# A change to a kernel

A Trainium2 kernel in raw Bass. Each change is traced through the code before it is run; then its result is given, and at the end why.

## The inputs

From the reference program:

~~~python
D_MODEL = 1024
BATCH = 1
SEQ = 512
DEPTH = 2
HEAD_DIM = 64
N_Q_HEADS = 8
N_KV_HEADS = 2
ATTN_WIDTH = N_Q_HEADS * HEAD_DIM
KV_WIDTH = N_KV_HEADS * HEAD_DIM
LRU_HEADS = 4
LRU_WIDTH = LRU_HEADS * HEAD_DIM
CONV_GROUPS = 4
CONV_WIDTH = CONV_GROUPS * HEAD_DIM
MIX_WIDTH = ATTN_WIDTH + LRU_WIDTH + CONV_WIDTH
IN_SPLITS = (ATTN_WIDTH, KV_WIDTH, KV_WIDTH, LRU_WIDTH, LRU_WIDTH, CONV_WIDTH, CONV_WIDTH, CONV_WIDTH)
IN_PROJ_WIDTH = sum(IN_SPLITS)
WINDOW = 128
BLOCK = 128
LRU_CONV_K = 4
SHORT_CONV_K = 3
LRU_C = 8.0
D_FF = ((8 * D_MODEL // 3 + 127) // 128) * 128
N_SUBLAYERS = 3
N_MOD = 3 * N_SUBLAYERS
EPS = 1e-6
NEG_INF = -1e30
GRID_W = 64
CTX_LEN = 256
N_MIXERS = 4
QBLOCK = 128
ROPE_BASE = 10000.0
LN_EPS = 1e-5
RMS_EPS = 1e-6
NEG_INF_2 = -1e30
DEEPNORM_ALPHA = (2.0 * DEPTH) ** 0.25
DEEPNORM_BETA = (8.0 * DEPTH) ** -0.25
MLA_HEADS = 16
MLA_NOPE_DIM = 64
MLA_ROPE_DIM = 32
MLA_V_DIM = 64
MLA_Q_LORA = 384
MLA_KV_LORA = 256
NA_HEADS = 16
NA_ROWS = 8
def setup_inputs(seed=0):
    out = dict(first_inputs(seed))
    for name, value in second_inputs(seed + 1).items():
        if name != "x":
            out[name + "_2"] = value
    return out
def setup_inputs(seed=0):
    import zlib
    import numpy as np
    out = dict(_drawn_inputs(seed))
    spreads = {}
    factors = {'attn_sinks': 2.971,
     'lru_gate_a_b': 8.0,
     'lru_gate_x_b': 8.0,
     'g_final': 2.831,
     'ctx_2': 5.454,
     'ada_b_2': 8.0,
     'ffn_conv_b_2': 37.583,
     'mla_q_norm_2': 8.0,
     'mla_kv_norm_2': 8.0,
     'mla_w_qb_2': 4.497,
     'na_rpb_2': 64.0}
    for name, (base, spread) in spreads.items():
        noise = np.random.default_rng([zlib.crc32(name.encode()), seed]).standard_normal(out[name].shape)
        drawn = base * np.exp(spread * noise) if base else spread * noise
        out[name] = jnp.asarray(drawn.astype(out[name].dtype))
    for name, factor in factors.items():
        out[name] = (out[name] * factor).astype(out[name].dtype)
    return out
~~~

## The kernel

This version passes the check below. Parts that the changes do not touch are left out, as marked.

~~~python
import numpy as np
import concourse.bass as bass
from concourse import mybir
F32 = mybir.dt.float32
F32R = mybir.dt.float32r
ACT = mybir.ActivationFunctionType
ALU = mybir.AluOpType
AX_X = mybir.AxisListType.X
ds = bass.ds
P = 128
D = 1024
S = 512
C = 256
KD = D // P
DEPTH = 2
FF = 2816
FC = FF // P
# ... lines 18 to 25 left out
NQ, HD = 8, 64
EPS_RMS, EPS_LN = 1e-6, 1e-5
ALPHA = (2.0 * DEPTH) ** 0.25
NEG = -1e30
# ... lines 30 to 32 left out
PER = 4
LQ, LKV, NOPE, ROPE = 384, 256, 64, 32
DQ = NOPE + ROPE
GRID, NA_ROWS, NA_COLS, QC, KC_ = 64, 8, 16, 16, 32
ROWS = S // GRID
WIDE = QC + KC_
BAND = [min(max(j * QC - NA_COLS // 2, 0), GRID - KC_) for j in range(GRID // QC)]
class Counts:
    def __init__(self):
        self.at = {}
# ... lines 43 to 49 left out
        self.eng, self.sem, self.n = eng, sem, 0
    def step(self, ins):
        ins.then_inc(self.sem, 1)
        self.n = self.n + 1
        return self.n
    def wait(self, value):
        self.eng.wait_ge(self.sem, value)
    def link(self, ins):
        self.wait(self.step(ins))
# ... lines 59 to 101 left out
    wp = weight_panels(w)
    return dict(kind="gu", iters=n // 2, shapes=[(KD, 2 * P)] * 2, n=n, wait_h=norm_first, gemv=gemv, conv=conv, k0=k0, N=N, ctx=ctx,
                dma=lambda i, j: [(None, wp[:, :, ds((j if conv is None else 1 - j) * FF + k0 * P + (i * 2 if j else i) * (P if j else 2 * P), 2 * P)])],
                totals=dict(g_read=n // 2, product=n // 2, hid_hi=n // 2, hid_lo=n // 2,
                            g_affine=n // 2 if conv is not None else 0, g_conv=n // 2 if conv is not None else 0,
                            u_affine=n // 2 if conv is not None else 0))
SUMS = {None: {}, "ln": {}, "square": dict(squared=KD, square_summed=1), "mean": dict(mean_summed=1)}
# ... lines 109 to 112 left out
    return dict(squared=KD - n, pre_summed=1)
def dn_step(w, half, gate, gemv, N=S, ctx=False, sums=None):
    k0, nk = HALVES[half]
    wp = weight_panels(w)
    return dict(kind="dn", iters=KD // 2, shapes=[(nk, P)] * 2, nk=nk, gate=gate, gemv=gemv, N=N, ctx=ctx, sums=sums,
                dma=lambda i, j: [(None, wp[:, k0:k0 + nk, ds(j * P + i * (2 * P), P)])],
                totals=dict(down0=KD // 2, down1=KD // 2, **(squares_before_tail(1) if sums == "square" else SUMS[sums])))
def proj_step(dma, gate, gemvs=(), ctx_gate=None, sums=None, order=tuple(range(KD))):
    return dict(kind="proj", iters=2, shapes=[(KD, 2 * P)] * 2, gate=gate, gemvs=list(gemvs), ctx_gate=ctx_gate, sums=sums, order=order, N=S, ctx=False,
                dma=dma, totals=dict(proj0=2, proj1=2, **(squares_before_tail(2) if sums == "square" else SUMS[sums])))
# ... lines 123 to 162 left out
    wp = weight_panels(a["mla_w_in_2"][0])
# ... lines 164 to 168 left out
    return dict(kind="mla_in", iters=1, shapes=[(KD, hi - lo) for lo, hi in spans] + [(KD, P)],
                dma=dma,
                totals=dict(low_out=4, low_sq=5, low_sum=2, low_dev=2, low_full=5, low_hi=5, low_lo=5,
                            pe_rot=1, pe_key=1, rope_in=48))
# ... lines 173 to 183 left out
    return dict(kind="mla", iters=n, shapes=[(3, PER * DQ), (2, PER * P)], dma=dma,
                totals=dict(fill_made=11 * n, fill_out=11 * n, q_rot=n,
                            s_made=pairs * n, s_max=units * n, s_exp=units * n, s_shared=units * n,
                            turned0=units * n, turned1=units * n, copied0=units * n, copied1=units * n,
                            s_weighted=pairs * n, s_kept=PER * n))
# ... lines 189 to 199 left out
    return dict(kind="na", iters=1, shapes=[(KD, 2 * P)] * len(NA_PANELS), dma=dma,
                totals=dict(fill_made=na_made(32), fill_out=33, bias_in0=PER // 2 * n * 16 * ROWS, bias_in1=PER // 2 * n * 16 * ROWS,
                            bias_made=2 * NA_ALL, na_mask=16, band_in=n * 16 * 4 * ROWS, s_biased=NA_ALL,
                            s_made=NA_ALL, s_max=NA_ALL, s_exp=NA_ALL, turned0=NA_ALL, turned1=NA_ALL,
                            copied0=NA_ALL, copied1=NA_ALL, s_weighted=NA_ALL, s_shared=NA_ALL, s_kept=KD, h_hi=KD, h_ready=KD))
# ... lines 205 to 228 left out
        tot.update(deviation=1)
    if mode == "ln_x":
        tot.update(centred=KD)
# ... lines 232 to 236 left out
        tot.update(x_new=KD)
    if mode in ("rms_h", "mod_h") or then:
        tot.update(h_full=KD, h_hi=KD, h_ready=KD)
    return dict(kind="norm", mode=mode, A=A, B=B, N=N, ctx=ctx, dst=dst, then=then, fused=fused, totals=tot)
# ... lines 241 to 244 left out
        tot.update(half_used=1, half_added=1, squared=2 * n, square_summed=2)
    if g is not None:
        tot.update(x_new=KD)
    return dict(kind="rms", then=then, tail=tail, mods=mods, g=g, totals=tot)
# ... lines 249 to 252 left out
        tot.update(ctx_used=1)
    return dict(kind="ln", tail=tail, A=A, B=B, then=then, totals=tot)
def end_step(tail, A, B):
    return dict(kind="end", tail=tail, A=A, B=B,
                totals=dict(half_used=1, half_added=1, mean_summed=2, centred=2 * KD, squared=2 * KD, square_summed=2, deviation=2, r_made=2, r_spread=2,
                            x_scaled=2 * KD, x_new=2 * KD, o_tr=4, o_out=4))
def mods_step(need, lo, hi, plus=(), half=()):
    return dict(kind="mods", need=need, spans=[(lo, hi, lo)] if isinstance(lo, int) else lo, plus=plus, half=half, totals={})
def plan_block1(a, col):
# ... lines 262 to 264 left out
    for l in range(DEPTH):
# ... lines 266 to 269 left out
        before = steps[-1] if l else None
# ... lines 271 to 274 left out
        if l == 0:
            steps += [dict(kind="context", totals=dict(hc_tr=KD, hc_in=KD))]
        steps += [
                  gu_step(w_gu[0], 1, False, free[2]),
# ... lines 279 to 285 stand in the diff
                  dn_step(w_dn[1], 0, m(8), free[1]),
                  gu_step(w_gu[1], 1, False, free[2]),
                  ]
        if l == DEPTH - 1:
# ... lines 290 to 309 stand in the diff
    wp = weight_panels(w)
    heads = w[0:512, :].rearrange("(g i d) n -> d g i n", g=2, d=HD)
    def dma(i, j):
        c = ds(j * 2 * P + i * (4 * P), 2 * P)
        return [(("k", 4, 8, 0, P), wp[:, 4:8, c]),
                (("k", 0, 4, 0, HD), heads[:, 0, :, c]),
                (("k", 0, 4, HD, P), heads[:, 1, :, c])]
    return dma
def build(nc, a, out):
    rows = vector_rows(a)
    col, at = {}, 0
# ... lines 321 to 329 left out
    for st in PLAN:
# ... lines 331 to 344 left out
    for st, following in zip(streams, streams[1:] + [None]):
        st["following"] = following
    for before, st in zip(PLAN, PLAN[1:]):
        st["pre"] = before if before["kind"] in ("rms", "ln") else None
    totals = Counts()
    for st in PLAN:
# ... lines 351 to 355 left out
    def sb(name, shape, dt=F32, at=None):
        size = 4 * int(np.prod(shape[1:]))
        off = place[0] if at is None else at
        if at is None:
            place[0] += -(-size // 32) * 32
        assert base + off + size <= nc.sbuf_usable_end, (name, base + off + size, nc.sbuf_usable_end)
        return nc.alloc_sbuf_tensor_at(name, shape, dt, offset=base + off)
# ... lines 363 to 366 left out
    h_hi = sb("h_hi", [P, KD * S], F32R)
    h_lo = sb("h_lo", [P, KD * S], F32R)
    raw = sb("raw", [P, 2, 2048])
    w_hi = sb("w_hi", [P, 2, 2048], F32R)
    w_lo = sb("w_lo", [P, 2, 2048], F32R)
    g_raw_at = place[0]
# ... lines 373 to 377 left out
    tmp = place[0]
# ... lines 379 to 387 left out
    ident = sb("ident", [P, P])
# ... lines 389 to 397 left out
    mq = sb("mq", [P, 4, S], at=hid)
    mk = sb("mk", [P, S], at=hid + 8192)
    mv = sb("mv", [P, 4, P], at=hid + 10240)
    lx = sb("lx", [P, 2, S], at=hid + 12288)
    lg = sb("lg", [P, 2, S], at=hid + 16384)
    sbt = sb("sbt", [P, 2, S], at=hid + 20480)
    sct = sb("sct", [P, 2, S], at=hid + 24576)
    sxt = sb("sxt", [P, 2, S], at=hid + 28672)
    alibi = sb("alibi", [P, NQ, 2 * P], at=hid + 32768)
# ... lines 407 to 413 stand in the diff
    lt = sb("lt", [P, 2, S], at=tmp + 12288)
    gate_w = sb("gate_w", [P, 2, 2, P], at=spare + 8192)
    small = sb("small", [P, 256], at=spare + 10240)
    sinks = small[:, 0:NQ]
    lsp = small[:, 16:16 + 4 * 2]
    sm = lambda k, n=4: small[:, 32 + 4 * k:32 + 4 * k + n]
# ... lines 420 to 465 left out
    ps_all = nc.alloc_psum_tensor("ps_all", [P, 8, S], F32)
    ps_g, ps_u, ps_d = ps_all[:, 0:2, :], ps_all[:, 2:4, :], ps_all[:, 4:6, :]
# ... lines 468 to 471 left out
    ln_stats = ps_all[:, 5, :], ps_all[:, 7, :]
    ps_mod, ps_s = ps_all[:, 6, :], ps_all[:, 7, :]
    names = sorted(set(totals.at) | {"raw_in0", "raw_in1", "w_split_hi", "w_split_lo", "panel_used",
                                     "gemv_in0", "gemv_in1", "gemv_done", "gemv_reduced", "rows_in", "const_in", "x_rows_in", "c_rows_in",
# ... lines 476 to 481 stand in the diff
        return slice(k * S + h * HT, k * S + (h + 1) * HT)
    def tail_name(t):
        return {"dn": "down", "proj": "proj"}[t["kind"]]
# ... lines 485 to 492 left out
    def w_view(t, slot, shape):
        nk, n = shape
        return t[:, slot, 0:nk * n].rearrange("p (k n) -> p k n", n=n)
    def ahead(st, i, j, last):
        per = len(st["shapes"])
        if j + 2 < per:
            return st, i, j + 2
        if not last:
            return st, i + 1, j + 2 - per
        f = st["following"]
        return (f, 0, j + 2 - per) if f is not None else None
# ... lines 504 to 556 left out
        for st in PLAN:
# ... lines 558 to 579 left out
                            sp.wait_ge(sem["gates_i"], b["gates_i"])
                        sp.dma_start(gate_w[q:q + HD, m, h // 2, q:q + HD], a[name][l, h]).then_inc(sem["misc_in"], 16)
# ... lines 582 to 605 left out
                    sp.wait_ge(sem["fill_out"], b["fill_out"] + (8 * i + 4 if i else 3))
# ... lines 607 to 667 left out
    def _(pool):
# ... lines 669 to 672 left out
        pool.memset(gate_w[:, :, :, :], 0.0).then_inc(sem["consts"], 1)
        pool.memset(table[:, :, :], 0.0).then_inc(sem["table_zero"], 1)
        def split_lo(target):
# ... lines 676 to 678 left out
            if in_parts(st):
                pool.wait_ge(sem["w_part_hi"], number(st, i, j) + 1 - ctx_first)
                nc.gpsimd.tensor_tensor(part_view(w_lo, st, j, 0), part_view(raw, st, j, 0), part_view(w_hi, st, j, 0).bitcast(F32), ALU.subtract).then_inc(sem["w_part_lo"], 1)
                pool.wait_ge(sem["w_split_hi"], number(st, i, j) + 1)
                nc.gpsimd.tensor_tensor(part_view(w_lo, st, j, 1), part_view(raw, st, j, 1), part_view(w_hi, st, j, 1).bitcast(F32), ALU.subtract).then_inc(sem["w_split_lo"], 1)
# ... lines 684 to 686 left out
            nc.gpsimd.tensor_tensor(v(w_lo), v(raw), v(w_hi).bitcast(F32), ALU.subtract).then_inc(sem["w_split_lo"], 1)
        def h_low(b, n, k, N, full, to):
            hi, lo = to
            pool.wait_ge(sem["h_hi"], b["h_hi"] + n + 1)
            nc.gpsimd.tensor_tensor(lo[:, k * N:(k + 1) * N], full, hi[:, k * N:(k + 1) * N].bitcast(F32),
                                    ALU.subtract).then_inc(sem["h_ready"], 1)
        split_lo((streams[0], 0, 0))
        split_lo((streams[0], 0, 1))
        for st in PLAN:
            b = st["base"]
            if st.get("inside"):
                continue
            if st["kind"] == "norm" and "h_ready" in st["totals"]:
# ... lines 700 to 712 stand in the diff
                if st["ctx"]:
                    for k in range(KD):
                        h_low(b, KD + k, k, C, o_ctx[:, k, :], (oc_hi, oc_lo))
# ... lines 716 to 721 left out
            elif st["kind"] == "na":
                pool.wait_ge(sem["na_mask"], 16)
                def made(u):
                    i, m = u // NA_N, u % NA_N
                    pair, j = m // 4, m % 4
                    if j == 0:
                        pool.wait_ge(sem[f"bias_in{pair}"], b[f"bias_in{pair}"] + (i + 1) * (2 * 16 * ROWS))
# ... lines 729 to 770 left out
        def high(n):
            h, k = n // KD, n % KD
            act.wait_ge(sem["h_full"], b["h_full"] + n + 1)
            c0 = st["then"][1] + k
            nc.scalar.activation(h_hi[:, half(k, h)], scaled[:, n % 2, :], ACT.Identity, bias=modc[:, c0:c0 + 1]).then_inc(sem["h_hi"], 1)
# ... lines 776 to 801 left out
        def high(n):
            h, k = n // KD, n % KD
            act.wait_ge(sem["h_full"], b["h_full"] + n + 1)
            nc.scalar.activation(h_hi[:, half(k, h)], scaled[:, n % 2, :], ACT.Identity, bias=lbs_col[:, k:k + 1]).then_inc(sem["h_hi"], 1)
        def keep(h):
            nc.scalar.activation(r_sb[:, h * HT:(h + 1) * HT], ln_stats[h][:, 0:HT], ACT.Copy).then_inc(sem["r_kept"], 1)
# ... lines 808 to 823 left out
    def end_act(st, b, act):
        square_of = squares.rearrange("p k n -> p (k n)")
        c_b = st["B"]
        def square(n):
# ... lines 828 to 830 left out
        def deviation(h):
            act.wait_ge(sem["square_summed"], b["square_summed"] + h + 1)
            nc.scalar.activation(dev_col[:, 2 * h:2 * h + 2], ln_stats[h][:, 0:2], ACT.Sqrt, bias=eps[:, 1:2]).then_inc(sem["deviation"], 1)
        def shifted(n):
            h, k = n // KD, n % KD
            act.wait_ge(sem["x_scaled"], b["x_scaled"] + n + 1)
            nc.scalar.activation(x[:, half(k, h)], x[:, half(k, h)], ACT.Identity, bias=colv[:, c_b + k:c_b + k + 1]).then_inc(sem["x_new"], 1)
        def rows_out(t):
            act.wait_ge(sem["o_tr"], b["o_tr"] + t + 1)
            nc.scalar.activation(x_out[:, t, :].rearrange("p (c n) -> p c n", c=2), ps_all[:, row_banks[t]:row_banks[t] + 2, :], ACT.Copy).then_inc(sem["o_out"], 1)
# ... lines 841 to 852 left out
            shifted(n)
        rows_out(2)
# ... lines 855 to 901 stand in the diff
            nm, es, su = (sm(q * 6 + t) for t in (1, 2, 3))
            nc.scalar.activation(es, nm, ACT.Exp, bias=sinks_col(h))
# ... lines 904 to 934 stand in the diff
            return nc.scalar.activation(low[:, k, 0:C], cbank[:, c * C:(c + 1) * C], ACT.Copy)
        places = [[(0, ps_g[:, 0, :], 0), (1, ps_g[:, 1, :], 1)], [(2, ps_u[:, 0, :], 0), (3, ps_u[:, 1, :], 1)], [(4, ps_g[:, 0, :], 0)]]
        def square(k0, k1):
# ... lines 938 to 941 left out
        def deviation(n):
            act.wait_ge(sem["low_sum"], b["low_sum"] + n + 1)
            pair = ((ps_g[:, 1, :], ps_s[:, 0:C]), (ps_u[:, 1, :], ps_mod[:, 0:C]))[n]
# ... lines 945 to 947 left out
        for j in range(3):
            act.wait_ge(sem["panel_used"], st["p0"] + j + 1)
# ... lines 950 to 955 left out
        act.wait_ge(sem["panel_used"], st["p0"] + 4)
        act.wait_ge(sem["rope_in"], 48)
        nc.scalar.activation(low_pe[:, C:T], ps_u[:, 0, :], ACT.Copy)
        nc.scalar.activation(low_pe[:, 0:C], ps_d[:, 1, 0:C], ACT.Copy).then_inc(sem["low_out"], 1)
# ... lines 960 to 965 left out
        nc.scalar.activation(kr[:, 0:C], low_pe[:, 0:C], ACT.Copy).then_inc(sem["act_chain"], 1)
# ... lines 967 to 981 left out
                act.wait_ge(sem["panel_used"], st["p0"] + 2 * i + 2)
# ... lines 983 to 1004 left out
            ins.then_inc(sem["fill_out"], 1)
# ... lines 1006 to 1017 left out
        def copy(u, g):
            n = u % MLA_N
            act.wait_ge(sem["turned0"], b["turned0"] + 2 * u + g + 1)
            if u >= 2:
                act.wait_ge(sem["s_weighted"], b["s_weighted"] + u - 1)
            t = 2 if MLA_PAIRS[n][1] else 6
            nc.scalar.activation(half_t(n, g, 0, t), ps_all[:, 4, 0:t * HD].rearrange("p (t q) -> p t q", q=HD), ACT.Copy).then_inc(sem["copied0"], 1)
        def keep(u):
            i, n = u // MLA_N, u % MLA_N
            hp, ctx, q = MLA_PAIRS[n]
            act.wait_ge(sem["s_weighted"], b["s_weighted"] + u + 1)
            N, to = (C, o_ctx) if ctx else (S, o_lat)
            nc.scalar.activation(to[:, 2 * i + hp, :], ps_all[:, 6, 0:N], ACT.Copy).then_inc(sem["s_kept"], 1)
# ... lines 1031 to 1058 left out
                act.wait_ge(sem["panel_used"], st["p0"] + na_panel(parts[-1]) + 1)
# ... lines 1060 to 1077 left out
            ins.then_inc(sem["fill_out"], 1)
        def exps(u):
            act.wait_ge(sem["s_max"], b["s_max"] + u + 1)
            if u >= 2:
                for h in range(2):
                    act.wait_ge(sem[f"turned{h}"], b[f"turned{h}"] + u - 1)
            for g in range(2):
                at = lambda t: stat[:, 8 * (u % 2) + 2 * t + g:8 * (u % 2) + 2 * t + g + 1]
                ins = nc.scalar.activation(prob_n[:, u % 2, g, :], ps_all[:, 2 * (u % 2) + g, :], ACT.Exp, bias=at(1), accum_out=at(2))
            ins.then_inc(sem["s_exp"], 1)
        def copy(u):
            act.wait_ge(sem["turned0"], b["turned0"] + u + 1)
            if u >= 2:
                act.wait_ge(sem["s_weighted"], b["s_weighted"] + u - 1)
            nc.scalar.activation(half_nt(u, 0), ps_all[:, 4, :].rearrange("p (u q) -> p u q", q=HD), ACT.Copy).then_inc(sem["copied0"], 1)
        def keep(u):
            act.wait_ge(sem["s_weighted"], b["s_weighted"] + u + 1)
            nc.scalar.activation(on_lat[:, u // 4, :].rearrange("p (r j q) -> p r j q", **permuted), ps_all[:, 6, :].rearrange("p (j r q) -> p r j q", **permuted),
                                 ACT.Copy).then_inc(sem["s_kept"], 1)
        def high(k):
            act.wait_ge(sem["s_kept"], b["s_kept"] + k + 1)
            nc.scalar.activation(h_hi[:, k * S:(k + 1) * S], on_lat[:, k, :], ACT.Copy).then_inc(sem["h_hi"], 1)
# ... lines 1100 to 1121 left out
    def _(act):
        ch = Chain(act, sem["act_chain"])
# ... lines 1124 to 1128 left out
                act.wait_ge(sem["panel_used"], n - 1)
# ... lines 1130 to 1134 left out
            act.wait_ge(sem["panel_used"], number(st, i, j) - 1)
# ... lines 1136 to 1146 left out
                act.wait_ge(sem["panel_used"], number(st, i, j) - 1)
# ... lines 1148 to 1154 left out
                act.wait_ge(sem["panel_used"], number(st, i, j) - 1)
# ... lines 1156 to 1171 left out
        for st in PLAN:
# ... lines 1173 to 1227 left out
                def high(i):
                    act.wait_ge(sem["product"], pr + i + 1)
                    nc.scalar.activation(hid_hi[:, ds(i * (2 * N), 2 * N)].rearrange("p (c n) -> p c n", c=2), prod_t[:, :, 0:N],
                                         ACT.Copy).then_inc(sem["hid_hi"], 1)
# ... lines 1232 to 1313 left out
            elif st["kind"] == "gather":
                act.wait_ge(sem["s_kept"], b["s_kept"])
                for k in range(KD):
                    nc.scalar.activation(h_hi[:, k * S:(k + 1) * S], (o_lat if st["ctx"] else on_lat)[:, k, :], ACT.Copy).then_inc(sem["h_hi"], 1)
                if st["ctx"]:
# ... lines 1319 to 1377 stand in the diff
                    pe.wait_ge(sem[f"at_pt{n // 2}"], b[f"at_pt{n // 2}"] + h)
                for j in range(2):
                    if n == 0 and j == 0:
                        continue
# ... lines 1382 to 1385 left out
        def values(h):
            i, g = h // 2, h % 2
            for n in range(2):
                pe.wait_ge(sem[f"at_pt{n}"], b[f"at_pt{n}"] + h + 1)
            if h >= 2 and g == 0:
                pe.wait_ge(sem["y_at"], b["y_at"] + i)
            for n in range(4):
                o = ps_s[g * HD:(g + 1) * HD, n * P:(n + 1) * P]
                for j in range(1 if n == 0 else 0, 2):
# ... lines 1395 to 1410 stand in the diff
            for k in ((0, 1, 2), (3, 4))[n]:
                pe.wait_ge(sem["low_sq"], b["low_sq"] + k + 1)
                first, last = k == 3 * n, k == 2 + 2 * n
                nc.tensor.matmul((ps_g, ps_u)[n][:, 1, :], mean_m[:, :], low_squares[n][:, k - 3 * n, C:T], start=first, stop=last)
                ins = nc.tensor.matmul((ps_s, ps_mod)[n][:, 0:C], mean_m[:, :], low_squares[n][:, k - 3 * n, 0:C], start=first, stop=last)
# ... lines 1416 to 1418 left out
        for j in range(4):
# ... lines 1420 to 1422 left out
            whi, wlo = (w_view(t, j % 2, st["shapes"][j]) for t in (w_hi, w_lo))
            if j == 0:
# ... lines 1425 to 1434 left out
                first_panel(st, [bank for bank, c0, c1, c in plans[j]]).then_inc(sem["panel_used"], 1)
# ... lines 1436 to 1906 left out
        def triple(o, whi, wlo, mhi, mlo, first, last):
            nc.tensor.matmul(o, whi, mhi, start=first, stop=False)
            nc.tensor.matmul(o, whi, mlo, start=False, stop=False)
            return nc.tensor.matmul(o, wlo, mhi, start=False, stop=last)
# ... lines 1911 to 2281 left out
    def mixer_dve(st, b, dve, ch, mix_gemv):
        l = st["l"]
        V = nc.vector
        cw = lambda name, t, c, taps: colv[:, col[name] + (l * taps + t) * 2 + c:col[name] + (l * taps + t) * 2 + c + 1]
# ... lines 2286 to 2291 left out
        V.tensor_scalar(s, z2, 1.0, None, ALU.mult).then_inc(sem["lam_in"], 1)
        dve.wait_ge(sem["lam_exp"], b["lam_exp"] + 1)
# ... lines 2294 to 2305 left out
        V.tensor_scalar(lsp[:, 4:6], s, -8.0, None, ALU.mult).then_inc(sem["lru_q"], 1)
        dve.wait_ge(sem["in_evac"], b["in_evac"] + 1)
        for c in range(2):
            ch.link(V.tensor_scalar(cx[:, c, :], lx[:, c, :], cw("lconv_w", 3, c, 4), cb("lconv_b", c), ALU.mult, ALU.add))
            for t in (1, 2, 3):
                o = cx[:, c, t:]
                ins = V.scalar_tensor_tensor(o, lx[:, c, 0:S - t], cw("lconv_w", 3 - t, c, 4), o, ALU.mult, ALU.add)
                if t < 3:
# ... lines 2314 to 2390 stand in the diff
        V = nc.vector
        for half, (ready, t_, ps, off) in enumerate((("g_affine", gate_t, ps_g, FC), ("u_affine", prod_t, ps_u, 0))):
# ... lines 2393 to 2427 left out
    def share(dve, ch, s_, ready, o):
        dve.wait_ge(sem["s_exp"], ready)
        ch.link(nc.vector.reciprocal(s_(3), s_(2)))
        nc.vector.tensor_scalar(o, ident[:, :], s_(3), None, ALU.mult).then_inc(sem["s_shared"], 1)
# ... lines 2432 to 2449 left out
        def copy(u, g):
            n = u % MLA_N
            dve.wait_ge(sem["turned1"], b["turned1"] + 2 * u + g + 1)
            if u >= 2:
                dve.wait_ge(sem["s_weighted"], b["s_weighted"] + u - 1)
            t = 2 if MLA_PAIRS[n][1] else 6
            V.tensor_copy(half_t(n, g, 1, t), ps_all[:, 5, 0:t * HD].rearrange("p (t q) -> p t q", q=HD)).then_inc(sem["copied1"], 1)
# ... lines 2457 to 2496 left out
        def copy(n):
            dve.wait_ge(sem["turned1"], b["turned1"] + n + 1)
            if n >= 2:
                dve.wait_ge(sem["s_weighted"], b["s_weighted"] + n - 1)
            V.tensor_copy(half_nt(n, 1), ps_all[:, 5, :].rearrange("p (u q) -> p u q", q=HD)).then_inc(sem["copied1"], 1)
# ... lines 2502 to 2511 left out
    def _(dve):
# ... lines 2513 to 2562 left out
        for st in PLAN:
# ... lines 2564 to 2582 left out
            elif kind == "norm":
# ... lines 2584 to 2586 left out
                A = lambda k: cols_of[:, st["A"] + k:st["A"] + k + 1]
                B = lambda k: cols_of[:, st["B"] + k:st["B"] + k + 1]
# ... lines 2589 to 2729 left out
                def mix_gemv(n):
                    if n < len(st["gemvs"]):
                        n_gemv[0] += 16
                        gemv(st["gemvs"][n], 0, 0, n_gemv[0])
# ... lines 2734 to 2779 left out
~~~

## The check

Each version is built for the chip and then run in the instruction-level simulator with its race detector on. The run must end, and the outputs must be finite and agree with the reference within bounds. A version can fail by a data race, a semaphore race, a deadlock, NaN or inf, wrong values, a read of memory that it has not written, or a refusal by the build. The simulator fills memory that was never written with NaN and refuses most reads of bytes that still belong to an earlier tile.

## Change 1, to the kernel above

~~~diff
--- before.py
+++ after.py
@@ -279,7 +279,7 @@
                   dn_step(w_dn[0], 1, m(2), free[3], sums="square")]
         steps += [rms_step((m(4), m(3)), steps[-1], mods_step(l * MOD_PANELS + 24, m(3), m(6), plus=[(m(4), gn(1))])),
                   mixer_step(a, l, [range(27, 32), range(70, 76)][l]),
-                  proj_step(mixer_out_dma(a["w_out"][l]), m(5), [range(32, 36), range(76, 81)][l], sums="square", order=(4, 5, 6, 7, 0, 1, 2, 3))]
+                  proj_step(mixer_out_dma(a["w_out"][l]), m(5), [range(32, 36), range(76, 81)][l], sums="square", order=MIX_ORDER)]
         steps += [rms_step((m(7), m(6)), steps[-1], mods_step(l * MOD_PANELS + 36, m(6), m(9), plus=[(m(7), gn(2))], half=[m(8)]))]
         free = [(36, 42, 46, 51), (81, 87, 91, None)][l]
         steps += [gu_step(w_gu[1], 0, True, free[0]),
@@ -290,20 +290,24 @@
             steps += [mods_of(0), norm_step("mod_h", CTX_COL + KD, CTX_COL, N=C, ctx=True, dst="c0")]
         steps += [dn_step(w_dn[1], 1, m(8), free[3], sums="square")]
     return steps
+MIX_PANELS = ("lx", "kv", "q0", "q1", "sc", "sx", "sb", "lg")
+MIX_FILLS = ((0,), (1,), (2, 3), (4,), (5, 6), (7,), (8,), (9,))
+MIX_ORDER = (0, 1, 6, 7, 2, 4, 5, 3)
 def mixer_step(a, l, gemvs):
     wp = weight_panels(a["w_in"][l])
-    starts = [768, 1024, 1536, 1792, 1280, 512]
+    starts = {"lx": 768, "kv": 512, "sc": 1536, "sx": 1792, "sb": 1280, "lg": 1024}
     def dma(i, j):
-        if j < 6:
-            return [(None, wp[:, :, starts[j]:starts[j] + 2 * P])]
+        name = MIX_PANELS[j]
+        if name in starts:
+            return [(None, wp[:, :, starts[name]:starts[name] + 2 * P])]
         out = []
         for c in range(2):
             for g in range(2):
-                head = g * 4 + 2 * (j - 6) + c
+                head = g * 4 + 2 * int(name[1]) + c
                 out.append((("cols", (2 * c + g) * HD, HD), wp[:, :, head * HD:head * HD + HD]))
         return out
     return dict(kind="mixer", iters=1, shapes=[(KD, 2 * P)] * 8, dma=dma, l=l, gemvs=list(gemvs), w=a["w_in"][l],
-                totals=dict(in_evac=8, lconv=2, gates_mm=2, gates_r=2, gates_i=2, lru_t=1, lru_m=1, lru_q=1, lru_h=1,
+                totals=dict(in_evac=13, mix_fill=5, lconv=2, gates_mm=2, gates_r=2, gates_i=2, lru_t=1, lru_m=1, lru_q=1, lru_a=1, lru_s=1,
                             gelu=1, y_lru=1, y_sc=1, lam_in=1, lam_exp=1, at_s_read=8, at_s=8, at_max=8, at_exp=8, at_p=8, at_t0=8, at_t1=8, at_pt0=8, at_pt1=8,
                             at_o=8, y_at=4, h_hi=8, h_ready=8, misc_in=160))
 def mixer_out_dma(w):
@@ -407,7 +411,7 @@
     att = sb("att", [P, 2, 4, 2 * P], at=hid + 40960)
     att_t = sb("att_t", [P, 2, 8, P], at=spare)
     accs = (acc, sb("acc_1", [P, 2, GP], at=spare + 4096))
-    diags = sb("diags", [P, 2, 4, P], at=tmp + 8192)
+    diags = sb("diags", [P, 2, 4, P], at=g_raw_at + 8192)
     cx = sb("cx", [P, 2, S], at=tmp)
     ga = sb("ga", [P, 2, S], at=tmp + 4096)
     gx = sb("gx", [P, 2, S], at=tmp + 8192)
@@ -476,6 +480,8 @@
                                      "consts", "act_chain", "dve_chain", "pool_chain", "stored", "table_in", "table_zero", "wide_in",
                                      "part_used", "w_part_hi", "w_part_lo"})
     sem = {n: nc.alloc_semaphore(n) for n in names}
+    def mixed(k):
+        return mq[:, k, :] if k < 4 else lt[:, k - 4, :] if k < 6 else sxt[:, k - 6, :]
     def src(st):
         return (hc, C) if st["ctx"] else (x, S)
     def half(k, h):
@@ -700,13 +706,11 @@
                 for k in range(KD):
                     h_low(b, k, k, st["N"], full_t[:, k % 2, 0:st["N"]], dst_of(st))
             elif st["kind"] == "mixer":
-                for j in range(6):
+                for j in range(7):
                     split_lo(ahead(st, 0, j, True))
-                order = [(4, lt[:, 0, :]), (5, lt[:, 1, :]), (6, sxt[:, 0, :]), (7, sxt[:, 1, :])] + [(i, mq[:, i, :]) for i in range(4)]
-                for j in (6, 7):
-                    split_lo(ahead(st, 0, j, True))
-                for n, (k, full) in enumerate(order):
-                    h_low(b, n, k, S, full, (h_hi, h_lo))
+                for n, k in enumerate(MIX_ORDER):
+                    h_low(b, n, k, S, mixed(k), (h_hi, h_lo))
+                split_lo(ahead(st, 0, 7, True))
             elif st["kind"] == "gather":
                 for k in range(KD):
                     h_low(b, k, k, S, (o_lat if st["ctx"] else on_lat)[:, k, :], (h_hi, h_lo))
@@ -855,47 +859,30 @@
         rows_out(3)
     def mixer_act(st, b, act, split_hi):
         l = st["l"]
-        dest = [lx[:, :, :], lg[:, :, :], sct[:, :, :], sxt[:, :, :], sbt[:, :, :], None, mq[:, 0:2, :], mq[:, 2:4, :]]
+        dest = dict(lx=lx[:, :, :], q0=mq[:, 0:2, :], q1=mq[:, 2:4, :], sc=sct, sx=sxt, sb=sbt, lg=lg)
         def evac(j):
             act.wait_ge(sem["panel_used"], st["p0"] + j + 1)
             pair = (ps_g, ps_u)[j % 2]
-            if j == 5:
+            if MIX_PANELS[j] == "kv":
                 nc.scalar.activation(mk[:, :], pair[:, 0, :], ACT.Copy)
                 nc.scalar.activation(mv[:, :, :].rearrange("p a b -> p (a b)"), pair[:, 1, :], ACT.Copy).then_inc(sem["in_evac"], 1)
             else:
-                nc.scalar.activation(dest[j], pair[:, :, :], ACT.Copy).then_inc(sem["in_evac"], 1)
+                nc.scalar.activation(dest[MIX_PANELS[j]], pair[:, :, :], ACT.Copy).then_inc(sem["in_evac"], 1)
             split_hi(ahead(st, 0, j, True))
-        act.wait_ge(sem["lam_in"], b["lam_in"] + 1)
-        nc.scalar.activation(sm(14, 2), sm(17, 2), ACT.Exp).then_inc(sem["lam_exp"], 1)
-        evac(0)
-        evac(1)
-        evac(2)
+        def fill_out(f):
+            j, c = 3 + f // 2, f % 2
+            if c:
+                act.wait_ge(sem["panel_used"], st["p0"] + j + 1)
+            else:
+                act.wait_ge(sem["mix_fill"], b["mix_fill"] + f // 2 + 1)
+            nc.scalar.activation(dest[MIX_PANELS[j]][:, c, :], ps_all[:, 2 + f % 2, :], ACT.Copy).then_inc(sem["in_evac"], 1)
+            if c and j < 7:
+                split_hi(ahead(st, 0, j, True))
         bc = lambda name, c: colv[:, col[name] + l * 2 + c:col[name] + l * 2 + c + 1]
-        for c in range(2):
-            act.wait_ge(sem["gates_mm"], b["gates_mm"] + 1)
-            nc.scalar.activation(ga[:, c, :], ps_d[:, c, :], ACT.Sigmoid, bias=bc("gate_a_b", c)).then_inc(sem["gates_r"], 1)
-        evac(3)
-        evac(4)
-        for c in range(2):
-            act.wait_ge(sem["gates_mm"], b["gates_mm"] + 2)
-            nc.scalar.activation(gx[:, c, :], ps_d[:, c, :], ACT.Sigmoid, bias=bc("gate_x_b", c)).then_inc(sem["gates_i"], 1)
-        act.wait_ge(sem["lru_q"], b["lru_q"] + 1)
-        act.wait_ge(sem["gates_r"], b["gates_r"] + 2)
-        for c in range(2):
-            ins = nc.scalar.activation(lt[:, c, :], ga[:, c, :], ACT.Tanh, scale=lsp[:, c:c + 1])
-        ins.then_inc(sem["lru_t"], 1)
-        act.wait_ge(sem["lru_t"], b["lru_t"] + 1)
-        evac(5)
-        for c in range(2):
-            ins = nc.scalar.activation(ga[:, c, :], ga[:, c, :], ACT.Exp, scale=lsp[:, 4 + c:5 + c])
-        ins.then_inc(sem["act_chain"], 1)
-        evac(6)
-        evac(7)
-        act.wait_ge(sem["lru_m"], b["lru_m"] + 1)
-        nc.scalar.activation(lt[:, :, :], lt[:, :, :], ACT.Sqrt, scale=2.0)
-        nc.scalar.activation(lg[:, :, :], lg[:, :, :], ACT.Gelu_apprx_tanh).then_inc(sem["gelu"], 1)
-        def high(n, k, full):
-            nc.scalar.activation(h_hi[:, k * S:(k + 1) * S], full, ACT.Copy).then_inc(sem["h_hi"], 1)
+        def gate(m, to, bias, done):
+            for c in range(2):
+                act.wait_ge(sem["gates_mm"], b["gates_mm"] + m + 1)
+                nc.scalar.activation(to[:, c, :], ps_d[:, c, :], ACT.Sigmoid, bias=bc(bias, c)).then_inc(sem[done], 1)
         def exps(h):
             q = h % 2
             act.wait_ge(sem["at_max"], b["at_max"] + h + 1)
@@ -904,31 +891,58 @@
             for n in range(4):
                 ins = nc.scalar.activation(att[:, q, n, :], att[:, q, n, :], ACT.Exp, bias=nm[:, n:n + 1], accum_out=su[:, n:n + 1])
             ins.then_inc(sem["at_exp"], 1)
-        exps(0)
-        act.wait_ge(sem["y_lru"], b["y_lru"] + 1)
-        high(0, 4, lt[:, 0, :])
-        high(1, 5, lt[:, 1, :])
-        act.wait_ge(sem["y_sc"], b["y_sc"] + 1)
-        high(2, 6, sxt[:, 0, :])
-        high(3, 7, sxt[:, 1, :])
-        for h in range(1, NQ):
-            exps(h)
-            pt_copy(act, b, h - 1)
-        pt_copy(act, b, NQ - 1)
+        def first_copy(h):
+            act.wait_ge(sem["at_t0"], b["at_t0"] + h + 1)
+            if h >= 2:
+                act.wait_ge(sem["at_o"], b["at_o"] + h - 1)
+            nc.scalar.activation(att_t[:, h % 2, 0:4, :], ps_d[:, 0, :].rearrange("p (j q) -> p j q", q=P), ACT.Copy).then_inc(sem["at_pt0"], 1)
+        def keep(i):
+            act.wait_ge(sem["at_o"], b["at_o"] + 2 * i + 2)
+            nc.scalar.activation(mq[:, i, :], ps_s[:, :], ACT.Copy).then_inc(sem["y_at"], 1)
+        def high(n):
+            k = MIX_ORDER[n]
+            if k < 4:
+                act.wait_ge(sem["y_at"], b["y_at"] + k + 1)
+            else:
+                name = "y_lru" if k < 6 else "y_sc"
+                act.wait_ge(sem[name], b[name] + 1)
+            nc.scalar.activation(h_hi[:, k * S:(k + 1) * S], mixed(k), ACT.Copy).then_inc(sem["h_hi"], 1)
+        act.wait_ge(sem["lam_in"], b["lam_in"] + 1)
+        nc.scalar.activation(sm(14, 2), sm(17, 2), ACT.Exp).then_inc(sem["lam_exp"], 1)
+        evac(0)
+        evac(1)
+        gate(0, ga, "gate_a_b", "gates_r")
+        act.wait_ge(sem["lru_q"], b["lru_q"] + 1)
+        act.wait_ge(sem["gates_r"], b["gates_r"] + 2)
+        for c in range(2):
+            ins = nc.scalar.activation(lt[:, c, :], ga[:, c, :], ACT.Tanh, scale=lsp[:, c:c + 1])
+        ins.then_inc(sem["lru_t"], 1)
+        evac(2)
+        gate(1, gx, "gate_x_b", "gates_i")
+        act.wait_ge(sem["lru_t"], b["lru_t"] + 1)
+        for c in range(2):
+            ins = nc.scalar.activation(ga[:, c, :], ga[:, c, :], ACT.Exp, scale=lsp[:, 4 + c:5 + c])
+        ins.then_inc(sem["lru_a"], 1)
+        act.wait_ge(sem["lru_m"], b["lru_m"] + 1)
+        nc.scalar.activation(lt[:, :, :], lt[:, :, :], ACT.Sqrt, scale=2.0).then_inc(sem["lru_s"], 1)
+        for u in range(NQ):
+            exps(u)
+            if u >= 3 and u % 2:
+                keep(u // 2 - 1)
+            for f in MIX_FILLS[u]:
+                fill_out(f)
+            if u == NQ - 1:
+                act.wait_ge(sem["in_evac"], b["in_evac"] + 13)
+                nc.scalar.activation(lg[:, :, :], lg[:, :, :], ACT.Gelu_apprx_tanh).then_inc(sem["gelu"], 1)
+            first_copy(u)
+        for n in range(7):
+            high(n)
+        keep(3)
+        high(7)
+        split_hi(ahead(st, 0, 7, True))
     def sinks_col(h):
         head = h // 2 + 4 * (h % 2)
         return sinks[:, head:head + 1]
-    def pt_copy(act, b, h):
-        act.wait_ge(sem["at_t0"], b["at_t0"] + h + 1)
-        if h >= 2:
-            act.wait_ge(sem["at_o"], b["at_o"] + h - 1)
-        nc.scalar.activation(att_t[:, h % 2, 0:4, :], ps_d[:, 0, :].rearrange("p (j q) -> p j q", q=P), ACT.Copy).then_inc(sem["at_pt0"], 1)
-        if h % 2 == 1:
-            i = h // 2
-            act.wait_ge(sem["at_o"], b["at_o"] + 2 * i + 2)
-            nc.scalar.activation(mq[:, i, :], ps_s[:, :], ACT.Copy).then_inc(sem["y_at"], 1)
-            act.wait_ge(sem["y_at"], b["y_at"] + i + 1)
-            nc.scalar.activation(h_hi[:, i * S:(i + 1) * S], mq[:, i, :], ACT.Copy).then_inc(sem["h_hi"], 1)
     def mla_in_act(st, b, act, split_hi):
         def evac(k, bank, cbank, c):
             nc.scalar.activation(low[:, k, C:T], bank, ACT.Copy)
@@ -1319,59 +1333,57 @@
                     for k in range(KD):
                         nc.scalar.activation(oc_hi[:, k * C:(k + 1) * C], o_ctx[:, k, :], ACT.Copy).then_inc(sem["h_hi"], 1)
     def mixer_pe(st, b, pe, reduce_gemv, triple, first_panel):
-        for j in range(8):
-            pair = (ps_g, ps_u)[j % 2]
+        gemvs = st["gemvs"]
+        def weights(j):
             pe.wait_ge(sem["w_split_lo"], st["p0"] + j + 1)
-            if j >= 2:
-                pe.wait_ge(sem["in_evac"], b["in_evac"] + j - 1)
-            whi, wlo = (w_view(t, j % 2, st["shapes"][j]) for t in (w_hi, w_lo))
-            if j == 0:
-                first_panel(st, [pair[:, c, :] for c in range(2)]).then_inc(sem["panel_used"], 1)
-                continue
+            return [w_view(t, j % 2, st["shapes"][j]) for t in (w_hi, w_lo)]
+        def rows_of(o, j, c):
+            whi, wlo = weights(j)
+            cc = slice(c * P, (c + 1) * P)
             for k in range(KD):
-                hh, hl = (t[:, k * S:(k + 1) * S] for t in (h_hi, h_lo))
-                for c in range(2):
-                    cc = slice(c * P, (c + 1) * P)
-                    if j == 5 and c == 1:
-                        continue
-                    ins = triple(pair[:, c, :], whi[:, k, cc], wlo[:, k, cc], hh, hl, k == 0, k == KD - 1)
-            if j == 5:
-                for t in range(4):
-                    tt = slice(t * P, (t + 1) * P)
-                    for k in range(KD):
-                        hh, hl = (u[:, k * S:(k + 1) * S][:, tt] for u in (h_hi, h_lo))
-                        ins = triple(pair[:, 1, tt], hh, hl, whi[:, k, P:2 * P], wlo[:, k, P:2 * P], k == 0, k == KD - 1)
-            ins.then_inc(sem["panel_used"], 1)
-            if 2 <= j <= 6 and j - 2 < len(st["gemvs"]):
-                reduce_gemv(st["gemvs"][j - 2])
-            if j in (2, 4):
-                m = j // 2 - 1
-                pe.wait_ge(sem["lconv"], b["lconv"] + 2)
-                if m == 0:
-                    pe.wait_ge(sem["misc_in"], 16 * 10 * (st["l"] + 1))
-                else:
-                    pe.wait_ge(sem["gates_r"], b["gates_r"] + 2)
-                for c in range(2):
-                    ins = nc.tensor.matmul(ps_d[:, c, :], gate_w[:, m, c, :], cx[:, c, :], start=True, stop=True)
-                ins.then_inc(sem["gates_mm"], 1)
-        pe.wait_ge(sem["in_evac"], b["in_evac"] + 8)
-        pe.wait_ge(sem["gates_i"], b["gates_i"] + 2)
+                ins = triple(o, whi[:, k, cc], wlo[:, k, cc], h_hi[:, k * S:(k + 1) * S], h_lo[:, k * S:(k + 1) * S], k == 0, k == KD - 1)
+            return ins
+        def tokens_of(o, j, c):
+            whi, wlo = weights(j)
+            for t in range(4):
+                tt = slice(t * P, (t + 1) * P)
+                for k in range(KD):
+                    hh, hl = (u[:, k * S:(k + 1) * S][:, tt] for u in (h_hi, h_lo))
+                    ins = triple(o[:, tt], hh, hl, whi[:, k, c * P:(c + 1) * P], wlo[:, k, c * P:(c + 1) * P], k == 0, k == KD - 1)
+            return ins
+        def gates(m):
+            pe.wait_ge(sem["lconv"], b["lconv"] + 2)
+            if m == 0:
+                pe.wait_ge(sem["misc_in"], 16 * 10 * (st["l"] + 1))
+            else:
+                pe.wait_ge(sem["gates_r"], b["gates_r"] + 2)
+            for c in range(2):
+                ins = nc.tensor.matmul(ps_d[:, c, :], gate_w[:, m, c, :], cx[:, c, :], start=True, stop=True)
+            ins.then_inc(sem["gates_mm"], 1)
+        def fill(f):
+            j, c = 3 + f // 2, f % 2
+            if f >= 2:
+                pe.wait_ge(sem["in_evac"], b["in_evac"] + f + 2)
+            rows_of(ps_all[:, 2 + f % 2, :], j, c).then_inc(sem["panel_used" if c else "mix_fill"], 1)
         def scores(h):
             i, g = h // 2, h % 2
             pr = slice(g * HD, (g + 1) * HD)
-            pair = (ps_g, ps_u)[g]
-            if h >= 2:
-                pe.wait_ge(sem["at_s_read"], b["at_s_read"] + h - 1)
+            if h == 0:
+                pe.wait_ge(sem["in_evac"], b["in_evac"] + 3)
+            else:
+                pe.wait_ge(sem["at_s_read"], b["at_s_read"] + h)
+            if h == 4:
+                pe.wait_ge(sem["in_evac"], b["in_evac"] + 5)
             for n in range(4):
                 q = mq[pr, i, n * P:(n + 1) * P]
-                o = pair[:, n // 2, (n % 2) * 2 * P:(n % 2 + 1) * 2 * P]
+                o = ps_g[:, n // 2, (n % 2) * 2 * P:(n % 2 + 1) * 2 * P]
                 if n == 0:
                     ins = nc.tensor.matmul(o[:, P:2 * P], q, mk[pr, 0:P], start=True, stop=True)
                 else:
                     ins = nc.tensor.matmul(o, q, mk[pr, (n - 1) * P:(n + 1) * P], start=True, stop=True)
             ins.then_inc(sem["at_s"], 1)
-        def weigh(h):
-            i, g = h // 2, h % 2
+        def turn(h):
+            g = h % 2
             pe.wait_ge(sem["at_p"], b["at_p"] + h + 1)
             for n in range(4):
                 if h >= 1 and n % 2 == 0:
@@ -1395,16 +1407,29 @@
                     ins = nc.tensor.matmul(o, mv[:, n - 1 + j, g * HD:(g + 1) * HD], att_t[:, g, 2 * n + j, :],
                                            start=(j == 0 or n == 0), stop=(j == 1))
             ins.then_inc(sem["at_o"], 1)
+        weights(0)
+        first_panel(st, [ps_g[:, c, :] for c in range(2)]).then_inc(sem["panel_used"], 1)
+        rows_of(ps_u[:, 0, :], 1, 0)
+        tokens_of(ps_u[:, 1, :], 1, 1).then_inc(sem["panel_used"], 1)
+        gates(0)
+        reduce_gemv(gemvs[0])
+        pe.wait_ge(sem["in_evac"], b["in_evac"] + 1)
+        rows_of(ps_g[:, 0, :], 2, 0)
+        rows_of(ps_g[:, 1, :], 2, 1).then_inc(sem["panel_used"], 1)
+        gates(1)
+        reduce_gemv(gemvs[1])
         scores(0)
-        for h in range(NQ):
-            if h + 1 < NQ:
-                scores(h + 1)
-            if h >= 1:
-                values(h - 1)
-            weigh(h)
-            if h == 2:
-                for n in range(5, len(st["gemvs"])):
-                    reduce_gemv(st["gemvs"][n])
+        pe.wait_ge(sem["gates_i"], b["gates_i"] + 2)
+        for u in range(NQ):
+            for f in MIX_FILLS[u]:
+                fill(f)
+            if u in (1, 3, 4, 6) and (1, 3, 4, 6).index(u) + 2 < len(gemvs):
+                reduce_gemv(gemvs[(1, 3, 4, 6).index(u) + 2])
+            if u + 1 < NQ:
+                scores(u + 1)
+            turn(u)
+            if u:
+                values(u - 1)
         values(NQ - 1)
     def mla_in_pe(st, b, pe, triple, first_panel, sum_half, spread_half):
         def sums(n):
@@ -2314,77 +2339,78 @@
                     ch.link(ins)
             ins.then_inc(sem["lconv"], 1)
         mix_gemv(1)
-        mix_gemv(2)
-        dve.wait_ge(sem["in_evac"], b["in_evac"] + 4)
-        ch.link(V.tensor_tensor(sct[:, :, :], sct[:, :, :], sxt[:, :, :], ALU.mult))
-        for c in range(2):
-            ch.link(V.tensor_scalar(sxt[:, c, :], sct[:, c, :], cw("sconv_w", 2, c, 3), None, ALU.mult))
-            for t in (1, 2):
-                o = sxt[:, c, t:]
-                ch.link(V.scalar_tensor_tensor(o, sct[:, c, 0:S - t], cw("sconv_w", 2 - t, c, 3), o, ALU.mult, ALU.add))
-        dve.wait_ge(sem["in_evac"], b["in_evac"] + 5)
-        V.tensor_tensor(sxt[:, :, :], sxt[:, :, :], sbt[:, :, :], ALU.mult).then_inc(sem["y_sc"], 1)
-        mix_gemv(3)
         dve.wait_ge(sem["lru_t"], b["lru_t"] + 1)
         ch.link(V.tensor_scalar(lx[:, :, :], lt[:, :, :], 1.0, None, ALU.add))
         ch.link(V.reciprocal(lx[:, :, :], lx[:, :, :]))
         V.tensor_tensor(lt[:, :, :], lt[:, :, :], lx[:, :, :], ALU.mult).then_inc(sem["lru_m"], 1)
-        mix_gemv(4)
-        dve.wait_ge(sem["gates_i"], b["gates_i"] + 2)
-        ch.link(V.tensor_tensor(gx[:, :, :], gx[:, :, :], cx[:, :, :], ALU.mult))
         for q in range(2):
             ch.link(V.memset(att[:, q, 0, 0:P], NEG))
         dve.wait_ge(sem["misc_in"], 160 * (l + 1))
+        heads = lambda t, n: t.rearrange("p (o k) -> p o k", o=1).broadcast_to([P, n, 2 * P])
         def soften(h):
             q, head = h % 2, h // 2 + 4 * (h % 2)
-            pair = (ps_g, ps_u)[q]
             mx, nm, es, su = (sm(q * 6 + t) for t in range(4))
             dve.wait_ge(sem["at_s"], b["at_s"] + h + 1)
             if h >= 2:
                 dve.wait_ge(sem["at_t1"], b["at_t1"] + h - 1)
                 V.memset(att[:, q, 0, 0:P], NEG)
-            ch.step(V.scalar_tensor_tensor(att[:, q, 0, P:2 * P], pair[:, 0, P:2 * P], HD ** -0.5, alibi[:, head, P:2 * P], ALU.mult, ALU.add))
-            ch.step(V.scalar_tensor_tensor(att[:, q, 1, :], pair[:, 0, 2 * P:4 * P], HD ** -0.5, alibi[:, head, :], ALU.mult, ALU.add))
-            for n in (2, 3):
-                last = V.scalar_tensor_tensor(att[:, q, n, :], pair[:, 1, (n - 2) * 2 * P:(n - 1) * 2 * P], HD ** -0.5, alibi[:, head, :], ALU.mult, ALU.add)
-                if n == 2:
-                    ch.step(last)
-            last.then_inc(sem["at_s_read"], 1)
+            ch.step(V.scalar_tensor_tensor(att[:, q, 0, P:2 * P], ps_g[:, 0, P:2 * P], HD ** -0.5, alibi[:, head, P:2 * P], ALU.mult, ALU.add))
+            ch.step(V.scalar_tensor_tensor(att[:, q, 1, :], ps_g[:, 0, 2 * P:4 * P], HD ** -0.5, alibi[:, head, :], ALU.mult, ALU.add))
+            V.scalar_tensor_tensor(att[:, q, 2:4, :], ps_g[:, 1, :].rearrange("p (n k) -> p n k", k=2 * P), HD ** -0.5, heads(alibi[:, head, :], 2),
+                                   ALU.mult, ALU.add).then_inc(sem["at_s_read"], 1)
             dve.wait_ge(sem["at_s_read"], b["at_s_read"] + h + 1)
             ch.link(V.tensor_reduce(mx, att[:, q, :, :], AX_X, ALU.max))
-            ch.link(V.tensor_scalar(mx, mx, sinks_col(h), None, ALU.max))
-            V.tensor_scalar(nm, mx, -1.0, None, ALU.mult).then_inc(sem["at_max"], 1)
+            V.tensor_scalar(nm, mx, sinks_col(h), -1.0, ALU.max, ALU.mult).then_inc(sem["at_max"], 1)
         def share(h):
             q = h % 2
             mx, nm, es, su = (sm(q * 6 + t) for t in range(4))
             dve.wait_ge(sem["at_exp"], b["at_exp"] + h + 1)
             ch.link(V.tensor_tensor(su, su, es, ALU.add))
             ch.link(V.reciprocal(su, su))
-            for n in range(4):
-                ins = V.tensor_scalar(diags[:, q, n, :], ident[:, :], su[:, n:n + 1], None, ALU.mult)
-            ins.then_inc(sem["at_p"], 1)
+            V.tensor_tensor(diags[:, q, :, :], ident.rearrange("p (o q) -> p o q", o=1).broadcast_to([P, 4, P]),
+                            su.rearrange("p (n o) -> p n o", o=1).broadcast_to([P, 4, P]), ALU.mult).then_inc(sem["at_p"], 1)
         def copy(h):
             dve.wait_ge(sem["at_t1"], b["at_t1"] + h + 1)
             if h >= 2:
                 dve.wait_ge(sem["at_o"], b["at_o"] + h - 1)
             V.tensor_copy(att_t[:, h % 2, 4:8, :], ps_d[:, 1, :].rearrange("p (j q) -> p j q", q=P)).then_inc(sem["at_pt1"], 1)
         soften(0)
-        dve.wait_ge(sem["gelu"], b["gelu"] + 1)
-        ch.link(V.memset(lt[:, :, 0:1], 1.0))
-        ch.link(V.tensor_tensor(gx[:, :, :], gx[:, :, :], lt[:, :, :], ALU.mult))
-        for c in range(2):
-            ch.link(V.tensor_tensor_scan(lx[:, c, :], ga[:, c, :], gx[:, c, :], 0.0, ALU.mult, ALU.add))
-        V.tensor_tensor(lt[:, :, :], lx[:, :, :], lg[:, :, :], ALU.mult).then_inc(sem["y_lru"], 1)
-        for h in range(NQ):
-            if h:
-                copy(h - 1)
-            share(h)
-            if h + 1 < NQ:
-                soften(h + 1)
-            if h == 0:
+        dve.wait_ge(sem["gates_i"], b["gates_i"] + 2)
+        ch.link(V.tensor_tensor(gx[:, :, :], gx[:, :, :], cx[:, :, :], ALU.mult))
+        for u in range(NQ):
+            share(u)
+            if u == 0:
+                mix_gemv(2)
+            elif u == 1:
+                dve.wait_ge(sem["lru_s"], b["lru_s"] + 1)
+                dve.wait_ge(sem["lru_a"], b["lru_a"] + 1)
+                ch.link(V.memset(lt[:, :, 0:1], 1.0))
+                ch.link(V.tensor_tensor(gx[:, :, :], gx[:, :, :], lt[:, :, :], ALU.mult))
+                for c in range(2):
+                    ch.link(V.tensor_tensor_scan(lx[:, c, :], ga[:, c, :], gx[:, c, :], 0.0, ALU.mult, ALU.add))
+            elif u == 2:
+                mix_gemv(3)
+            elif u == 3:
+                mix_gemv(4)
+            elif u == 5:
+                dve.wait_ge(sem["in_evac"], b["in_evac"] + 9)
+                ch.link(V.tensor_tensor(sct[:, :, :], sct[:, :, :], sxt[:, :, :], ALU.mult))
+                for c in range(2):
+                    ch.link(V.tensor_scalar(sxt[:, c, :], sct[:, c, :], cw("sconv_w", 2, c, 3), None, ALU.mult))
+                    for t in (1, 2):
+                        o = sxt[:, c, t:]
+                        ch.link(V.scalar_tensor_tensor(o, sct[:, c, 0:S - t], cw("sconv_w", 2 - t, c, 3), o, ALU.mult, ALU.add))
+            elif u == 6:
+                dve.wait_ge(sem["in_evac"], b["in_evac"] + 11)
+                V.tensor_tensor(sxt[:, :, :], sxt[:, :, :], sbt[:, :, :], ALU.mult).then_inc(sem["y_sc"], 1)
+            if u + 1 < NQ:
+                soften(u + 1)
+            copy(u)
+            if u == 4:
                 for n in range(5, len(st["gemvs"])):
                     mix_gemv(n)
-        copy(NQ - 1)
+        dve.wait_ge(sem["gelu"], b["gelu"] + 1)
+        V.tensor_tensor(lt[:, :, :], lx[:, :, :], lg[:, :, :], ALU.mult).then_inc(sem["y_lru"], 1)
     def conv_taps(st, b, i, dve, ch):
         N, p0 = st["N"], st["p0"]
         wc, bc = st["conv"]
~~~

### Trace

1. Hunks, in order.
 - Plan: proj `order` becomes `MIX_ORDER` = (0,1,6,7,2,4,5,3).
 - `mixer_step`: panels are now lx, kv, q0, q1, sc, sx, sb, lg. Totals: `in_evac` 13, `mix_fill` 5, new `lru_a` and `lru_s`, no `lru_h`.
 - `diags` (4096 bytes) moves from `tmp + 8192` to `g_raw_at + 8192`.
 - `mixed(k)` names mq, lt or sxt.
 - Pool: seven low splits, eight `h_low`, then the last split.
 - ACT: evac 0-2, ten `fill_out`, one `keep` per pair of heads, late `high`.
 - PE: panels 3-7 become half-panel fills into banks 2 and 3; all scores go to `ps_g`; turns and values are interleaved.
 - DVE: LRU, short conv and gemvs move into the head loop; three operations are fused.

2. Panel contents. Old starts 768, 1024, 1536, 1792, 1280, 512 went to lx, lg, sct, sxt, sbt, kv. The new dictionary gives each name the same start. q0 and q1 use `int(name[1])` = 0 and 1 where `j - 6` stood. `fill_out` sends f=0 to `mq[:,2,:]` and f=1 to `mq[:,3,:]`, which are q1's two column halves. This closes.

3. Counts. `evac(0..2)` bring `in_evac` to 3, and `fill_out(f)` brings it to f+4, so f=9 gives 13, the total. Even fills step `mix_fill` (five). Odd fills step `panel_used`, with 3 direct panels: eight. `at_s`, `at_p` and `at_o` remain 8, and `y_at` remains 4.

4. Are banks 2 and 3 overwritten too early? `fill(f)` waits for `in_evac` f+2, which `fill_out(f-2)` gives. f=2 waits for 4 (fill_out 0), f=6 for 8 (fill_out 4), f=9 for 11 (fill_out 7). f=0 and 1 follow `scores(0)`, whose wait for 3 covers `evac(1)` reading `ps_u`. Panel 2 in `ps_g` waits for 1, so `evac(0)` has read it. Closed by `b["in_evac"] + f + 2`.

5. Scores share banks 0 and 1. `scores(h)` waits for `at_s_read` h, given by the last reader of `soften(h-1)`. DVE is strict FIFO, so the two preceding reads complete earlier. `scores(4)` needs q1 and waits for 5, which is fill_out(0) and (1). `scores(0)` waits for 3, covering mk, mv and q0.

6. Is there a cycle? Trip u=0: PE runs fill(0), scores(1), turn(0); ACT runs exps(0), fill_out(0), first_copy(0); DVE runs share(0), gemv 2, soften(1), copy(0). turn(0) needs `at_p` 1 from share(0), which needs only exps(0). No cycle.
 Trip u=3: PE fill(4) needs 6, from ACT's u=2. ACT keep(0) needs `at_o` 2, from values(1) in PE's u=2. PE values(2) needs `y_at` 1, given by that keep before fill_out(4). DVE soften(4) needs scores(4), issued before turn(3).
 Trip u=7: fill(9) needs 11, from ACT's u=5. keep(2) needs `at_o` 6, from PE's u=6. values(6) then gets `y_at` 3. values(7) gives `at_o` 8, then keep(3) and high(7) run.

7. Gemvs. PE reduces n=2,3,4,5 at u=1,3,4,6; DVE makes them at u=0,2,3,4. If gemv 4 at DVE u=3 waits for reduction 3, that sits in PE's u=3 before scores(4) and behind values(1) only, so no cycle. Gemv 5 would wait for reduction 4, in PE's u=4 behind fill(6), which needs fill_out(4) from ACT's u=3. The bodies and SP's load order are left out.

8. LRU. ACT Tanh waits for `lru_q` and `gates_r`; Exp on ga waits for `lru_t`, so Tanh has read ga. DVE computes lt/(1+lt) after `lru_t` and gives `lru_m`; Sqrt follows and gives `lru_s`. DVE at u=1 waits for both `lru_s` and `lru_a` before lt and ga are touched. gx*cx waits for `gates_i` and is linked. The final product waits for `gelu`, which waits for `in_evac` 13, both lg halves. The scans and the preceding product are linked.

9. Short conv. At u=5 DVE waits for 9, i.e. f=5: sc (f=2,3) and sx (f=4,5) are present. At u=6 it waits for 11, i.e. f=7: sb is present. The ACT trips giving these are u=4 and u=5. Closed.

10. Does `high` overwrite h_hi while PE still reads it? ACT ran fill_out(9), which waits for `panel_used` p0+8, before any `high`. Pool's h_lo writes wait for `h_hi`, so they follow too. high(0), (1), (4) find y_at 1, 2, 3; k=6,7 wait for `y_sc`, k=4,5 for `y_lru`. Pool and ACT use the same `MIX_ORDER`, and proj receives it as well.

11. Weight splits. ACT splits ahead of 0-2 in evac, of 3-6 in odd fills, and of 7 after high(7). Pool takes 0-6, the eight lows, then 7: the same relative order. Panel 7 (slot 1) is split after fill_out(5), when panel 5 is used. The last split is proj's second panel; the mixer needs nothing from it.

12. diags. Old `tmp + 8192` is gx, now live until u=1 while share(0) writes diags at u=0, so the move is needed. What stands at `g_raw_at + 8192`? Those lines are left out. Printed mixer calls are `gemv(..., 0, 0, n_gemv[0])`, and `gemv_in0`/`gemv_in1` suggest two slots, so an unused second slot is consistent. Whether SP prefetches there during the mixer is not printed. Reuse of diags[q]: share(h) follows soften(h), which waited for `at_t1` h-1, so turn(h-2) has read them.

13. Statistics. Could exps(h) overwrite su before share(h-2)'s multiply read it? soften(h) waited for turn(h-2), which waited for `at_p`; `at_max` then carries that to ACT. nm is rewritten only after `at_exp` of h-2. Both NEG memsets precede soften(0), linked.

14. Fused operands. `att[:, q, 2:4, :]`, the bank-1 view and the broadcast alibi are all [P,2,256], with one PSUM input, within the PSUM page's limit of one. The diags product is [P,4,128] with three matching shapes, all SBUF from partition 0, so no cross-quadrant pair arises. max then mult by -1 gives the same nm. `ident.rearrange` acts on the object without a slice; `squares.rearrange` is printed in the same form.

15. `act_chain` loses one hand increment that bypassed the Chain counter. No printed line waits on `act_chain`; the dispatch lines are left out. `gates(0)` runs one panel earlier, but it waits for `lconv`, after `in_evac` 1 and so after the first panel.

16. att_t on `spare` also covers `acc_1` at +4096; the mixer gemv passes index 0, and turn and copy stay ordered by `at_pt` and `at_o`. ps_d is free for turn(0) through the `gates_i` wait.

17. No printed line yields a fault. The riskiest new access is diags in the gemv region; the mixer's slot-0 call is what supports it, with SP's side unseen. Next come the reused banks 2 and 3, closed by `in_evac` f+2. The forecast is a pass, with the doubt on the diags alias.

Verdict before the run: it passes the check (chance of passing: 77 in 100).

### Result

The version passed the check.

## Why change 1 passed

A near version failed with a data race:

~~~text
RaceCondition: Single-core race (core 0)
READ(lg_82) without proper synchronization with prior op WRITE(lg_82) which is Activation instruction #215, but this READ is only synchronized with Activation instructions through #214.
Prior Instruction I-3307 : ACT Activation wait:S[mix_fill]>=5 out=[dt.float32@lg_82_set:[[1024, 128], [1, 512]]] in=[dt.float32@ps_all_set+1024:[[4096, 128], [1, 512]], 0, 1, 0] func=ActivationFunctionType.Copy  update:S[in_evac]++1
Current Instruction I-3321 : ACT Activation out=[dt.float32@lg_82_set:[[1024, 128], [1, 1024]]] in=[dt.float32@lg_82_set:[[1024, 128], [1, 1024]], 0, 1, 0] func=ActivationFunctionType.Gelu_apprx_tanh  update:S[gelu]++1
~~~

From that version to this one:

~~~diff
--- before.py
+++ after.py
@@ -933,4 +933,5 @@
                 fill_out(f)
             if u == NQ - 1:
+                act.wait_ge(sem["in_evac"], b["in_evac"] + 13)
                 nc.scalar.activation(lg[:, :, :], lg[:, :, :], ACT.Gelu_apprx_tanh).then_inc(sem["gelu"], 1)
             first_copy(u)
~~~

The fragile place is the Gelu on `lg`. Panel "lg" is the last in `MIX_PANELS`, so `fill_out(8)` and `fill_out(9)` write its halves on ACT, and the in-place Gelu reads both on ACT in trip u=7. `act.wait_ge(sem["in_evac"], b["in_evac"] + 13)` keeps this right: 3 evacs plus 10 fills make 13, so both copies have completed.

The near version lacks only that wait. Its message names the pair: I-3307 waits for `mix_fill` 5 and reads `ps_all_set+1024`, bank 2, so it is `fill_out(8)`. I-3321 is the Gelu over 1024 columns, ordered only through Activation #214, one short of #215. `fill_out(9)`, issued immediately before the Gelu, is not named but had no completion wait either.

The deciding rule comes from the message: issue order on ACT does not order a read behind ACT's own write. The skill page on VectorE agrees, and reports a stale ScalarE accumulator read too. In the kernel before the change, `evac(1)` filled `lg` early, and ACT's later `act.wait_ge(sem["lru_t"], b["lru_t"] + 1)` waited on an instruction issued after that write. Whether this exact copy and Gelu pair goes stale on a chip was not run.

The trace in hindsight. The forecast was right. Step 8 decided it: `gelu` "waits for `in_evac` 13, both lg halves", with step 3 counting f=9 to 13. It did not say that both writer and reader are on ACT, and step 17 ranked `diags` as the riskiest access instead.

Step 7 is false where it puts reduction 3 "behind values(1) only": PE issues `fill(4)` first in u=3, and that waits for `in_evac` 6, given by `fill_out(2)` in ACT's u=2. Still no cycle.

Steps 7, 12 and 15 rested on left-out lines. The pass settles for the simulator the `diags` place, the gemv order and the dropped `act_chain` increment.

To carry over. When a change moves an engine's buffer writes close before that same engine's read of the buffer, look for a wait on the last write's completion semaphore, and count that its value covers every partial write.
